# A change to a kernel

A Trainium2 kernel in raw Bass. Each change is traced through the code before it is run; then its result is given, and at the end why.

## The inputs

From the reference program:

~~~python
D_MODEL = 1024
BATCH = 1
SEQ = 1024
DEPTH = 2
DEC_BATCH = 8
DEC_SEQ = 1
PAST_LEN = 4096
PAGE_SIZE = 128
HEAD_DIM = 64
ROT_DIM = HEAD_DIM // 4
ROPE_THETA = 500000.0
DILATED_GROUPS = ((128, 1), (512, 4), (2048, 16))
N_GROUPS_A = len(DILATED_GROUPS)
N_HEADS_A = D_MODEL // HEAD_DIM
N_HEADS_B = D_MODEL // HEAD_DIM
N_KV_HEADS_B = 2
GQA_B = N_HEADS_B // N_KV_HEADS_B
WINDOW_B = 128
BLOCK_B = 128
D_FF = 2816
CONV_W = 3
N_MIXERS = 2
N_LAYERS_A = (DEPTH + 1) // 2
N_LAYERS_B = DEPTH // 2
ALPHA = (2.0 * DEPTH) ** 0.25
BETA = (8.0 * DEPTH) ** -0.25
LN_EPS = 1e-5
NEG_INF = -1e30
SCALE = 1.0 / math.sqrt(HEAD_DIM)
kernel_name = "hybrid_dilated_swa_sink_convffn_step"
~~~

The reference program's inputs, by name, type and shape:

~~~text
x_prompt: float32 [1, 1024, 1024]
x_sample: float32 [8, 1, 1024]
cache_a1: float32 [1, 8, 2, 128, 16, 64]
cache_a2: float32 [1, 8, 2, 512, 16, 64]
cache_a3: float32 [1, 8, 2, 2048, 16, 64]
cache_b: float32 [1, 8, 2, 128, 2, 64]
state_ffn: float32 [2, 8, 2, 2816]
w_qkv_a: float32 [1, 1024, 9216]
w_o_a: float32 [1, 1024, 1024]
w_qkv_b: float32 [1, 1024, 1280]
b_qkv_b: float32 [1, 1280]
sinks_b: float32 [1, 16]
w_o_b: float32 [1, 1024, 1024]
b_o_b: float32 [1, 1024]
w_up: float32 [2, 1024, 5632]
conv_w: float32 [2, 3, 2816]
conv_b: float32 [2, 2816]
w_down: float32 [2, 2816, 1024]
ln_g: float32 [2, 2, 1024]
ln_b: float32 [2, 2, 1024]
~~~

## The kernel

This version passes the check below. Parts that the changes do not touch are left out, as marked.

~~~python
import math
from contextlib import ExitStack
import numpy as np
import concourse.bass as bass
from concourse import mybir
F32 = mybir.dt.float32
F32R = mybir.dt.float32r
ALU = mybir.AluOpType
ACT = mybir.ActivationFunctionType
AX_X = mybir.AxisListType.X
P = 128
D = 1024
SEQ = 1024
NS = 8
T = SEQ + NS
PAST = 4096
HD = 64
# ... lines 18 to 21 left out
NG = len(GROUPS)
# ... lines 23 to 31 left out
PAIRS = NH // 2
QT = SEQ // P
FT = DFF // P
CHUNKS = ((0, 352), (352, 352), (704, T - 704))
NCH = len(CHUNKS)
CW = 352
KEYS = 128
def f32(ap):
    return ap.bitcast(F32)
def need(eng, sem, count):
    if isinstance(count, int) and count <= 0:
        return
    eng.wait_ge(sem, count)
def need_apart(eng, sem, count, steps):
    need(eng, sem, count)
# ... lines 47 to 61 left out
def product(pe, out, w_hi, w_lo, x_hi, x_lo, first, last):
    pe.matmul(out, w_hi, x_hi, start=first, stop=False)
    pe.matmul(out, w_hi, x_lo, start=False, stop=False)
    return pe.matmul(out, w_lo, x_hi, start=False, stop=last)
# ... lines 66 to 71 left out
def class_major(ap, g):
    return ap.rearrange("p (i c) -> p c i", c=DIL[g])
def class_tiles(ap, g):
    return ap.rearrange("p (c i) -> p c i", c=DIL[g])
# ... lines 76 to 95 left out
def mixer_a(nc, x_hi, x_lo, dram, s_roll):
    ctx = ExitStack()
    sems = []
    with ctx:
        def sb(name, shape, dt=F32):
            return ctx.enter_context(nc.sbuf_tensor("a_" + name, shape, dt))
        def ps(name):
            return ctx.enter_context(nc.psum_tensor("a_" + name, [P, 512], F32))
        def sem(name):
            return semaphore(nc, "a_" + name, sems)
        raw = sb("raw", [P, 2, KT, P])
        v_hi = sb("v_hi", [P, QT, P], F32R)
        v_lo = sb("v_lo", [P, QT, P], F32R)
        vt = sb("vt", [P, T])
# ... lines 110 to 112 left out
        mask3 = sb("mask3", [P, P])
        ident = sb("ident", [P, P])
        ev = sb("ev", [P, 2, CW])
        rot = sb("rot", [P, CW])
        qp = sb("qp", [P, 2, CW])
        sp = sb("sp", [P, 2, 2, 2, 2 * P])
# ... lines 119 to 144 stand in the diff
        pt_bank = [ps(f"probsT{i}") for i in range(2)]
        pv_bank = ps("pv")
        x_bank = ps("vT_factors")
        s_const, s_xhi, s_xlo, s_sel = (sem(x) for x in ("const", "xhi", "xlo", "selr"))
# ... lines 149 to 155 stand in the diff
            sem(x) for x in ("scores", "masked", "probs", "ptr", "pthi", "ptlo", "pv", "oev"))
        s_sttr, s_stcp, s_stout, s_srin, s_dve, s_dd, s_mw, s_f, s_fb, s_fbm, s_fbr, s_oout = (
            sem(x) for x in ("sttr", "stcp", "stout", "srin", "dve", "dd", "mw", "f", "fb", "fbm", "fbr", "oout"))
        s_dcon, s_dvs, s_lden, s_ddiag, s_qz, s_gz, s_qbd, s_key, s_val = (
            sem("d_" + x) for x in ("con", "vs", "last_den", "diag", "qz", "gz", "qbd", "key", "val"))
        s_dmin, s_dexp, s_dstep, s_dnorm, s_dtr, s_dpts, s_dn, s_dfin, s_dpn, s_dom, s_dot = (
            sem("d_" + x) for x in ("min", "exp", "step", "norm", "tr", "pts", "dn", "fin", "pn", "om", "ot"))
        ring = [raw[:, 0]] + [units_kv[:, k] for k in (0, 2, 1, 3, 4, 5, 6, 7)]
        RD = len(ring)
        d_in = [sem(f"d_unit{i}") for i in range(RD)]
# ... lines 166 to 171 left out
        probs = vt[:, 0:2 * NG * (KEYS + 1)].rearrange("p (h c) -> p h c", h=2)
# ... lines 173 to 195 left out
            return divmod(i, NG)
        def merged(i, s):
            q, g = pair_group(i)
            if not 0 <= i < NI or q == 0 or g == 0 or s < 2:
                return None
            return q, 4 * (g - 1) + 2 * (s - 2)
# ... lines 202 to 207 stand in the diff
        def send_stats(queue, q):
            need(queue, s_stcp, q)
            need(queue, s_f, q - 1)
            queue.dma_start(dram["st_scr"], stT[:, :]).then_inc(s_stout, 16)
        def fetch_stats(queue, q, arrived, *which):
            need(queue, s_stout, q * 16)
            for w in which:
                src = dram["st_scr"][w * 48:(w + 1) * 48, :].rearrange("(g h j) i -> g (h j i)", g=NG, h=2)
                queue.dma_start(sr[:, w, 0, :], src[0].rearrange("(r i) -> r i", i=P)).then_inc(arrived, 16)
                for h in range(2):
                    row = src[1, h * SEQ:(h + 1) * SEQ].rearrange("(c b j i) -> b j c i", c=4, b=2, i=32)
                    for b in range(2):
                        queue.dma_start(
                            sr[8 * h + 4 * b:8 * h + 4 * b + 4, w, 1, :].rearrange("j (c i) -> j c i", c=4),
                            row[b]).then_inc(arrived, 16)
                    row = src[2, h * SEQ:(h + 1) * SEQ].rearrange("(c j i) -> j c i", c=16, i=8)
                    queue.dma_start(sr[8 * h:8 * h + 8, w, 2, :].rearrange("j (c i) -> j c i", c=16),
                                   row).then_inc(arrived, 16)
        def store_merged(queue, p):
            need(queue, s_fbr, 8 * (p + 1))
            queue.dma_start(dram["o_scr"][p * P:(p + 1) * P, 0:SEQ], o[:, p % 2, 0, 0:SEQ]).then_inc(s_oout, 16)
        ctx.callback(clear, nc, sems)
        block = ctx.enter_context(nc.Block())
        @block.sync
        def _(sp_e):
# ... lines 233 to 235 left out
            load_block(0)
            for i in range(6):
                sp_e.dma_start(o[:, i // NG, i % NG, :], dram["xT"][i * P:(i + 1) * P, :]).then_inc(x_in[i], 16)
            load_block(1)
            for i in range(6, KT):
                sp_e.wait_ge(s_xlo, i - 5)
# ... lines 242 to 248 stand in the diff
                for dst, src in pieces[2 * u:2 * u + 2]:
                    sp_e.dma_start(dst, src).then_inc(s_roll, 16)
            def load_unit(i):
                kind, g, b = units[i]
                slot = i % RD
                if i < RD:
                    sem_of, count = ((s_wlo, NB - 1), (s_gemm, 3 * (NB - 1)), (s_gemm, 3 * (NB - 1)), (s_gemm, 3 * NB),
                                     (s_gemm, 3 * NB))[i] if i < 5 else (s_scores, 4 * (NU - SUPER))
# ... lines 257 to 266 left out
            def store_turned(i1, r):
                q1, g1 = pair_group(i1)
# ... lines 269 to 273 left out
            def body(u, i, s):
                q, g = pair_group(i)
                if attends(u):
                    roll(u)
                    if s == 0:
                        need(sp_e, s_evac, 9 * (i + 1))
                        sp_e.dma_start(dram["vT"][g][q * P:(q + 1) * P, :], vt[:, :]).then_inc(s_vout, 16)
# ... lines 281 to 304 left out
            sp_e.dma_start(dram["o_scr"].rearrange("(m p) s -> p m s", p=P)[:, :, SEQ:T], ot).then_inc(s_oout, 16)
# ... lines 306 to 310 left out
        def _(act):
            def split_w(b):
                act.wait_ge(w_in[b % 2], 16 * (b // 2 + 1))
                need(act, s_gemm, 3 * (b - 1))
                act.copy(w_hi[:, b % 2], raw[:, b % 2]).then_inc(s_whi, 1)
            split_w(0)
            for i in range(KT):
                act.wait_ge(x_in[i], 16)
                act.copy(x_hi[:, i, :], o[:, (i % 6) // NG, i % NG, :]).then_inc(s_xhi, 1)
            def copy_stats(q):
                need(act, s_sttr, q)
                need(act, s_stout, 16 * (q - 1))
                act.copy(stT[:, :], x_bank[0:96, 0:P]).then_inc(s_stcp, 1)
            def weigh(q):
                need(act, s_dd, q)
                act.activation(mw[:, :, :], dd[:, :, :], ACT.Exp).then_inc(s_mw, 1)
            def exponentials(u):
                i, s = divmod(u, SUPER)
                q, g = pair_group(i)
                for j in range(2):
                    w0 = first_key(u, j)
# ... lines 332 to 337 left out
            def evacuate_o(u):
# ... lines 339 to 343 left out
                for h in range(2):
                    rows = slice(HD * h, HD * h + HD)
# ... lines 346 to 348 left out
            def high_probs(u):
                need(act, s_pv, 2 * u)
                for j in range(2):
                    c0 = 2 * first_key(u, j)
                    need(act, s_ptr, 2 * u + j + 1)
                    act.copy(pt_hi[:, j, c0:], pt_bank[j][:, c0:]).then_inc(s_pthi, 1)
            def high_v(u, i, s):
                need(act, s_vtr, 2 * i + s + 1)
                need(act, s_pv, 2 * (u - 1))
                act.copy(v_hi[:, 4 * s:4 * s + 4, :].rearrange("p a b -> p (a b)"), x_bank[:, :]).then_inc(s_vhi, 1)
            def high_turned(i1, r):
                g1 = i1 % NG
                off, width = CHUNKS[r % 3]
                n = min(width, SEQ - off)
                need(act, s_qp, 6 * i1 + r + 1)
# ... lines 364 to 371 stand in the diff
                if c < 6:
                    need(act, s_qp, 6 * i1 + c - 1)
# ... lines 374 to 380 stand in the diff
                    act.copy(ev[:, c % 2, 0:width], bank[:, 0:width]).then_inc(s_evac, 1)
                elif c < 6:
                    act.mul(ev[:, c % 2, 0:width], bank[:, 0:width], -SCALE).then_inc(s_evac, 1)
                else:
                    n = min(width, SEQ - off)
                    if n < width:
                        act.copy(vt[:, SEQ:T], bank[:, n:width])
                    a, b = off // DIL[g1], (off + n) // DIL[g1]
                    act.copy(class_tiles(vt[:, 0:SEQ], g1)[:, :, a:b], class_major(bank[:, 0:n], g1)).then_inc(s_evac, 1)
# ... lines 390 to 422 left out
            for half in range(2):
                for g in range(NG):
                    act.wait_ge(s_dtr, half * NG + g + 1)
                    act.copy(pts[:, half, g, :], (pv_bank, gb[0])[(half * NG + g) % 2][:, 0:P]).then_inc(s_dpts, 1)
# ... lines 427 to 429 left out
        def _(pool):
            def split_w(b):
                pool.wait_ge(s_whi, b + 1)
                pool.tensor_tensor(w_lo[:, b % 2], raw[:, b % 2], f32(w_hi[:, b % 2]), ALU.subtract).then_inc(s_wlo, 1)
            def turn(i1, r):
                g1, k = i1 % NG, 6 * i1 + r
                off, width = CHUNKS[r % 3]
# ... lines 437 to 442 stand in the diff
                need(pool, s_t1, k + 1)
                need(pool, s_t2, k + 1)
                pool.tensor_tensor(qp[:, r % 2, 0:width], rot[:, 0:width], qp[:, r % 2, 0:width],
                                   ALU.add).then_inc(s_qp, 1)
# ... lines 447 to 455 stand in the diff
                    split_w(3 * (i + 1) + SPLIT_AT[s])
                if i == -1 and s == 0:
                    pool.wait_ge(s_const, 16 * 6)
                if projects(i):
                    for r in TURNED_AT[s]:
                        turn(i + 1, r)
# ... lines 462 to 464 left out
            pool.wait_ge(s_t2, 6 * NI)
            pool.memset(qbd[0], 0.0).then_inc(s_qz, 1)
            pool.wait_ge(s_t1, 6 * NI)
            pool.memset(qbd[1], 0.0).then_inc(s_qz, 1)
            pool.wait_ge(s_kqhi, 6 * NI)
            pool.wait_ge(s_qz, NG)
            for g in range(NG):
                for h in range(2):
                    rows = slice(HD * h, HD * h + HD)
                    dst = qbd[g][rows].rearrange("r b m c -> r b (m c)")[:, :, h:h + 18 * (PAIRS - 1) + 1:18]
                    last = pool.tensor_copy(dst, qs[rows, g].rearrange("r m s -> r s m"))
            last.then_inc(s_qbd, 1)
            pool.wait_ge(s_qp, 6 * NI)
            for dst, name in ((sel_h, "sel_h"), (sel_b, "sel_b"), (own, "own")):
                pool.dma_start(dst, dram[name]).then_inc(s_dcon, 16)
            pool.wait_ge(s_vout, 16 * NI)
            for g in range(NG):
                pool.dma_start(vs[:, g], dram["vT"][g].rearrange("(m p) s -> p m s", p=P)[:, :, SEQ:T]).then_inc(s_dvs, 16)
            fetch_stats(pool, PAIRS, s_lden, 1)
        @block.vector
        def _(dve):
            swap = [i ^ (ROT // 2) if i < ROT else i for i in range(32)]
            for i in range(KT):
                dve.wait_ge(s_xhi, i + 1)
# ... lines 489 to 495 stand in the diff
                return ap if g == 0 else ap.rearrange("r (i c) -> r i c", c=DIL[g])
            def step(q, idx, ins):
                ins.then_inc(s_dve, 1)
                need(dve, s_dve, q * 8 + (idx + 1 - 8))
            def differences(q):
                need(dve, s_srin, min(q * (16 * 14), (PAIRS - 1) * 16 * 14 + 16 * 7))
                nm, idx = sr[:, 0], 0
                step(q, 0, dve.tensor_tensor(plain(mt[:, :], 1), plain(nm[:, 0, :], 1), natural(nm, 1), ALU.min))
                step(q, 1, dve.tensor_tensor(plain(mt[:, :], 2), plain(mt[:, :], 2), natural(nm, 2), ALU.min))
                for g in range(NG):
                    last = dve.tensor_tensor(plain(dd[:, g, :], g), plain(mt[:, :], g), natural(nm, g), ALU.subtract)
                last.then_inc(s_dd, 1)
            def factors(q):
# ... lines 509 to 511 left out
                den = sr[:, 1]
                for g in range(NG):
                    last = dve.tensor_tensor(plain(dd[:, g, :], g), plain(mw[:, g, :], g), natural(den, g), ALU.mult)
                step(q, 2, last)
                step(q, 3, dve.tensor_tensor(mt[:, :], dd[:, 0, :], dd[:, 1, :], ALU.add))
                step(q, 4, dve.tensor_tensor(mt[:, :], mt[:, :], dd[:, 2, :], ALU.add))
                step(q, 5, dve.reciprocal(mt[:, :], mt[:, :]))
                for g in range(NG):
                    last = dve.tensor_tensor(fw[:, g, :], mw[:, g, :], mt[:, :], ALU.mult)
                step(q, 6, last)
                need(dve, s_fb, 8 * (q - 1))
                step(q, 7, dve.tensor_copy(f_hi[:, :, :], fw[:, :, :]))
                dve.tensor_tensor(f_lo[:, :, :], fw[:, :, :], f32(f_hi[:, :, :]), ALU.subtract).then_inc(s_f, 1)
            def merge_tile(q, j):
                p, k = q - 1, 8 * (q - 1) + j
                if j == 0:
# ... lines 528 to 538 stand in the diff
                need(dve, s_ptr, 2 * (u - 1))
                for j in range(2):
                    w0 = first_key(u, j)
                    for h in range(2):
                        c = g * 16 + h * 8 + 2 * s + j
                        mk = mask3[:, :] if g == 2 else mask[:, w0:]
                        need(dve, s_scores, 4 * u + 3 + h)
                        dve.tensor_tensor_reduce(out=sp[:, u % 2, j, h, w0:],
                                                 in0=s_bank[h][:, 2 * P * j + w0:2 * P * (j + 1)], in1=mk,
                                                 scale=1.0, scalar=3.0e38, op0=ALU.add, op1=ALU.min,
                                                 accum_out=st[:, q % 2, c:c + 1]).then_inc(s_masked, 1)
            def low_probs(u):
                for j in range(2):
                    c0 = 2 * first_key(u, j)
                    need(dve, s_pthi, 2 * u + j + 1)
                    dve.tensor_tensor(pt_lo[:, j, c0:], pt_bank[j][:, c0:], f32(pt_hi[:, j, c0:]),
                                      ALU.subtract).then_inc(s_ptlo, 1)
            def low_v(i, s):
                need(dve, s_vhi, 2 * i + s + 1)
                dve.tensor_tensor(v_lo[:, 4 * s:4 * s + 4, :].rearrange("p a b -> p (a b)"), x_bank[:, :],
                                  f32(v_hi[:, 4 * s:4 * s + 4, :].rearrange("p a b -> p (a b)")),
                                  ALU.subtract).then_inc(s_vlo, 1)
            def turn(i1, r):
# ... lines 562 to 565 left out
                dve.stream_shuffle(rot[:, 0:width], ev[:, r % 2, 0:width], mask=swap).then_inc(s_shuf, 1)
                need(dve, s_shuf, k + 1)
                dve.tensor_tensor(rot[:, 0:width], rot[:, 0:width], sin[:, off:off + width], ALU.mult).then_inc(s_t1, 1)
# ... lines 569 to 597 left out
            def smallest(half):
                dve.wait_ge(s_dcon, 48)
                dve.wait_ge(s_key, fours - 1 + half)
                dve.tensor_reduce(nmx[:, half:half + 1], key_bank[half][:, 0:NG * kc], op=ALU.min,
                                  axis=AX_X).then_inc(s_dmin, 1)
            def normalise(half):
# ... lines 604 to 606 left out
                dve.tensor_scalar(probs[:, half, :], probs[:, half, :], den[:, col], None, ALU.mult).then_inc(s_dnorm, 1)
# ... lines 608 to 648 left out
            dve.tensor_tensor(ot, pv_bank[:, 0:PAIRS * NS].rearrange("p (m s) -> p m s", m=PAIRS), ot2,
                              ALU.add).then_inc(s_dot, 1)
        @block.tensor
        def _(pe):
            def stats_transpose(q):
                need(pe, s_probs, 4 * NG * SUPER * q)
                need(pe, s_vlo, 2 * min(NG * q + 1, NI))
                need(pe, s_fbm, 8 * (q - 1))
                pe.transpose(x_bank[0:96, 0:P], st[:, (q - 1) % 2, :], ident[:, :]).then_inc(s_sttr, 1)
            def spread_factors(q, j):
                if j == 0:
                    need(pe, s_f, q)
# ... lines 661 to 685 stand in the diff
                if s in (0, 2):
                    need(pe, s_vlo, 2 * i + 1 + s // 2)
                for j in range(2):
                    need(pe, s_ptlo, 2 * u + j + 1)
                    b0 = first_key(u, j) // P
                    for b in range(b0, 2):
                        kt = 2 * s + j - 1 + b
                        cols = slice(b * 2 * P, (b + 1) * 2 * P)
                        last = product(pe, pv_bank[:, 2 * P * j:2 * P * (j + 1)], v_hi[:, kt, :], v_lo[:, kt, :],
# ... lines 695 to 780 left out
            def value_four(n):
# ... lines 782 to 789 left out
                for x in range(2):
                    for j in range(4):
                        rows = slice(32 * j, 32 * j + 32)
# ... lines 793 to 796 left out
            def spread_own():
                pe.wait_ge(s_dn, 1)
                for half in range(2):
                    for g in range(NG):
                        dst = gb[1][:, g * PAIRS * NS:(g + 1) * PAIRS * NS].rearrange("p (m s) -> p m s", s=NS)
                        last = pe.matmul(dst[:, :, 4 * half:4 * half + 4], sel_h, dn[:, half, g], start=True, stop=True)
                last.then_inc(s_dfin, 1)
            def gather_heads(half):
                pe.wait_ge(s_dom, half + 1)
                dst = pv_bank[:, 0:PAIRS * NS].rearrange("p (m s) -> p m s", s=NS)
# ... lines 807 to 860 left out
        for what, k, at in NORM:
            if norm_block(stage, what, at) == b:
                yield stage, what, k
def trunk(nc, x_hi, x_lo, dram, layer):
# ... lines 865 to 868 left out
    with ctx:
        def sb(name, shape, dt=F32):
            return ctx.enter_context(nc.sbuf_tensor(f"t{layer}_" + name, shape, dt))
        def sem(name):
            return semaphore(nc, f"t{layer}_" + name, sems)
# ... lines 874 to 896 left out
        s_const, s_bias, s_ohi, s_olo, s_set = (sem(x) for x in ("const", "bias", "ohi", "olo", "set"))
        o_in = [sem(f"o_in{i}") for i in range(4)]
        w_in = [sem(f"w_in{i}") for i in range(RING)]
        s_whi, s_blk = sem("whi"), sem("blk")
        s_wlo = [sem("wlo_pool"), sem("wlo_dve")]
        s_ze, s_zx, s_z, s_add = (sem(x) for x in ("ze", "zx", "z", "add"))
        s_gev, s_hist, s_save, s_cv, s_conv, s_silu, s_mul, s_hhi, s_hlo = (
            sem(x) for x in ("gev", "hist", "save", "cv", "conv", "silu", "mul", "hhi", "hlo"))
        s_mean, s_zc, s_sq, s_red, s_var, s_sd, s_rstd, s_norm, s_xhi, s_y, s_yodd, s_ln, s_out = (
            sem(x) for x in ("mean", "zc", "sq", "red", "var", "sd", "rstd", "norm", "xhi", "y", "yodd", "lnd", "out"))
# ... lines 907 to 943 left out
        def _(sp):
# ... lines 945 to 966 left out
            for b in range(1, N_BLOCKS):
                kind, c, m, j = slots[b]
                load_w(b)
                if b == 3:
                    for dst, name in ((state[:, :, :, :], "state"), (taps[:, :, :], "taps"), (ln[:, :, :, :], "ln")):
                        sp.dma_start(dst, dram[name][layer]).then_inc(s_const, 16)
# ... lines 973 to 992 left out
        def _(act):
            def split(b):
# ... lines 995 to 997 left out
                act.copy(w_hi[:, b % RING, cols], raw[:, b % RING, cols]).then_inc(s_whi, 1)
            def split_o(c, q):
                src, hi, _ = o_part(c, q)
                act.wait_ge(o_in[q], 16 * (c + 1))
                act.copy(hi, src).then_inc(s_ohi, 1)
            def evacuate_z(b, kind, c, m):
# ... lines 1004 to 1009 left out
                else:
                    act.copy(zt[:, zi % 3, 0:n], z_bank[m % 2][:, 0:n]).then_inc(s_ze, 1)
# ... lines 1012 to 1015 left out
            def high_h(c, m):
                n = CHUNKS[c][1]
                act.wait_ge(s_mul, unit(c, m) + 1)
                act.copy(h_hi[:, m, 0:n], acc[:, unit(c, m) % 3, 0:n]).then_inc(s_hhi, 1)
            def gate_rows(b, c, m):
# ... lines 1021 to 1024 left out
                act.copy(gbuf[:, m % 2, 2:2 + n], g_bank[m % 2][:, 0:n]).then_inc(s_gev, 1)
# ... lines 1026 to 1094 left out
        def _(pool):
# ... lines 1096 to 1103 left out
            def add_z(kind, c, m):
# ... lines 1105 to 1113 left out
                first = z[:, zp, 0, 0:n] if m == 1 else sums[:, 0:n]
# ... lines 1115 to 1120 left out
            def norm(stage, what, k):
                n, zp, part = CHUNKS[stage % NCH][1], stage % 2, stage // NCH
# ... lines 1123 to 1168 left out
        def _(dve):
# ... lines 1170 to 1174 left out
            def split_o(c, q):
                src, hi, lo = o_part(c, q)
                dve.wait_ge(s_ohi, 4 * c + q + 1)
                dve.tensor_tensor(lo, src, f32(hi), ALU.subtract).then_inc(s_olo, 1)
            def residual(kind, c, m):
                zi, (off, n) = z_index(kind, c, m), CHUNKS[c]
                stage = stage_of(kind, c)
                dst = z[:, stage % 2, m, 0:n]
# ... lines 1183 to 1300 left out
        def _(pe):
# ... lines 1302 to 1323 left out
            def multiply(b):
                kind, c, m, j = slots[b]
                n, nk, wp = CHUNKS[c][1], pieces(b), b % RING
                first, last_block = kind != "d" or j == 0, kind != "d" or j == 2
# ... lines 1328 to 1354 left out
def mixer_b(nc, x_hi, x_lo, dram):
    ctx = ExitStack()
    sems = []
    with ctx:
        def sb(name, shape, dt=F32):
            return ctx.enter_context(nc.sbuf_tensor("b_" + name, shape, dt))
        def ps(name):
            return ctx.enter_context(nc.psum_tensor("b_" + name, [P, 512], F32))
        def sem(name):
            return semaphore(nc, "b_" + name, sems)
# ... lines 1365 to 1370 left out
        q_lo = sb("q_lo", [P, 2, SEQ], F32R)
        v_hi = sb("v_hi", [P, NKV_B, QT, 2, HD], F32R)
        v_lo = sb("v_lo", [P, NKV_B, QT, 2, HD], F32R)
        vt = sb("vt", [P, T])
# ... lines 1375 to 1381 left out
        t2 = sb("t2", [P, CW])
        qp = sb("qp", [P, 2, CW])
# ... lines 1384 to 1418 left out
        s_bank = [ps(f"scores{h}") for h in range(2)]
# ... lines 1420 to 1422 left out
        s_const, s_prep = sem("const"), sem("prep")
        w_in = [sem("w_in0"), sem("w_in1")]
        s_whi, s_wlo, s_gemm, s_evac = (sem(x) for x in ("whi", "wlo", "gemm", "evac"))
        s_shuf, s_t1, s_t2, s_qp, s_rhi, s_rlo = (sem(x) for x in ("shuf", "t1", "t2", "qp", "rhi", "rlo"))
# ... lines 1427 to 1461 left out
        def _(sp_e):
# ... lines 1463 to 1465 left out
            def store(r):
                off, width = CHUNKS[r % 3]
                need(sp_e, s_qp, r + 1)
                if r < 6:
                    rows = slice(HD * (r // 3), HD * (r // 3) + HD)
# ... lines 1471 to 1521 left out
        def _(act):
# ... lines 1523 to 1538 left out
            def high(r):
                off, width = CHUNKS[r % 3]
                n = min(width, SEQ - off)
                dst = k_hi[:, r // 3, off:off + n] if r < 6 else q_hi[:, r // 3 % 2, off:off + n]
# ... lines 1543 to 1545 left out
                elif r % 3 == 2:
                    m = r // 3 - 2
                    act.wait_ge(s_dz, 2)
                    for h in range(2):
                        rows = slice(HD * h, HD * h + HD)
# ... lines 1551 to 1558 left out
            def evacuate_o(s):
# ... lines 1560 to 1563 left out
                for h in range(2):
                    rows = slice(64 * h, 64 * h + 64)
# ... lines 1566 to 1568 left out
            def exponentials(s):
                need(act, s_min, s + 1)
                for i in range(2):
                    w0 = first_key(s, i)
# ... lines 1573 to 1621 left out
        def _(pool):
            def rotate(r):
# ... lines 1624 to 1626 left out
                pool.tensor_tensor(t2[:, 0:width], ev[:, r % 2, 0:width], cos[:, off:off + width],
                                   ALU.mult).then_inc(s_t2, 1)
# ... lines 1629 to 1632 left out
                pool.tensor_tensor(qp[:, r % 2, 0:width], rot[:, 0:width], t2[:, 0:width], ALU.add).then_inc(s_qp, 1)
            def low(r):
# ... lines 1635 to 1638 left out
                hi, lo = (k_hi[:, r // 3], k_lo[:, r // 3]) if r < 6 else (q_hi[:, r // 3 % 2], q_lo[:, r // 3 % 2])
                pool.tensor_tensor(lo[:, off:off + n], qp[:, r % 2, 0:n], f32(hi[:, off:off + n]),
                                   ALU.subtract).then_inc(s_rlo, 1)
            pool.memset(probs[:, :, :], 0.0).then_inc(s_dz, 1)
            pool.memset(qbd[:, :, :, :], 0.0).then_inc(s_dz, 1)
            pool.wait_ge(s_const, 16 * 6)
# ... lines 1645 to 1647 left out
            for u in range(2):
                need(pool, s_vev, u + 1)
                for kv in range(NKV_B):
                    src = vraw[:, :, kv, :].unsqueeze(2).broadcast_to((P, 4, 2, HD))
                    hi, lo = v_hi[:, kv, 4 * u:4 * u + 4], v_lo[:, kv, 4 * u:4 * u + 4]
                    pool.tensor_copy(hi, src).then_inc(s_vhi, 1)
                    need(pool, s_vhi, 2 * u + kv + 1)
                    pool.tensor_tensor(lo, src, f32(hi), ALU.subtract).then_inc(s_vlo, 1)
# ... lines 1656 to 1665 left out
        def _(dve):
            swap = [i ^ (ROT // 2) if i < ROT else i for i in range(32)]
            def split(b):
                need(dve, s_whi, b + 1)
                dve.tensor_tensor(w_lo[:, b % 2], raw[:, b % 2], f32(w_hi[:, b % 2]), ALU.subtract).then_inc(s_wlo, 1)
            def rotate(r):
# ... lines 1672 to 1675 left out
                dve.stream_shuffle(rot[:, 0:width], ev[:, r % 2, 0:width], mask=swap).then_inc(s_shuf, 1)
                need(dve, s_shuf, r + 1)
                dve.tensor_tensor(rot[:, 0:width], rot[:, 0:width], sin[:, off:off + width], ALU.mult).then_inc(s_t1, 1)
            def mask_scores(s):
                n, j = divmod(s, PER)
                need(dve, s_ptr, 2 * (s - 2))
                for i in range(2):
                    w0 = first_key(s, i)
# ... lines 1684 to 1693 left out
                dve.tensor_tensor(ts[:, s % 3], nm[:, s % 3], sink, ALU.subtract).then_inc(s_shift, 1)
            def invert(s):
                need(dve, s_probs, 4 * s + 4)
                need(dve, s_es, s + 1)
                dve.tensor_tensor(den[:, s % 3], den[:, s % 3], es[:, s % 3], ALU.add).then_inc(s_den, 1)
# ... lines 1699 to 1701 left out
                for i in range(2):
                    w0 = first_key(s, i)
                    for h in range(2):
                        dve.tensor_scalar(sp[:, s % 3, i, h, w0:], sp[:, s % 3, i, h, w0:],
                                          rden[:, s % 3, i, h:h + 1], None, ALU.mult).then_inc(s_normed, 1)
            def low_probs(s):
                for i in range(2):
                    c0 = 2 * first_key(s, i)
                    need(dve, s_pthi, 2 * s + i + 1)
                    dve.tensor_tensor(pt_lo[:, s % 2, i, c0:], pt_bank[i][:, c0:], f32(pt_hi[:, s % 2, i, c0:]),
                                      ALU.subtract).then_inc(s_ptlo, 1)
            split(0)
            dve.wait_ge(s_const, 16 * 6)
            dve.tensor_scalar(nsink[:, :], nsink[:, :], -1.0, None, ALU.mult)
            dve.tensor_scalar(bias[:, 3:], bias[:, 3:], -SCALE, None, ALU.mult).then_inc(s_prep, 1)
# ... lines 1717 to 1729 left out
            def smallest():
# ... lines 1731 to 1736 left out
                dve.tensor_tensor(dts, nmx, sink[:, 0:1].broadcast_to((P, 2)), ALU.add).then_inc(s_dmin, 1)
# ... lines 1738 to 1750 left out
            def own_heads():
# ... lines 1752 to 1756 left out
                for half in range(2):
                    last = dve.tensor_reduce(om2[:, half, :], om[:, half].rearrange("p (k d) -> p d k", k=NKV_B), op=ALU.add,
                                             axis=AX_X)
# ... lines 1760 to 1768 left out
            def finish_samples():
                dve.wait_ge(s_dfin, 1)
                src = gemm_bank[:, PAIRS * NS:2 * PAIRS * NS].rearrange("p (m s) -> p m s", s=NS)
                dve.tensor_tensor(ot[:, :, :], src, ot2[:, :, :], ALU.add).then_inc(s_dot, 1)
# ... lines 1773 to 1793 left out
        def _(pe):
# ... lines 1795 to 1805 left out
            def part(n, j):
# ... lines 1807 to 1819 left out
            def scores(s):
# ... lines 1821 to 1824 left out
                for i in range(2):
                    t, w0 = 2 * j + i, first_key(s, i)
                    for h in range(2):
                        rows = slice(64 * h, 64 * h + 64)
                        qc, kc = slice(t * P, (t + 1) * P), slice((t - 1) * P + w0, (t + 1) * P)
                        product(pe, s_bank[h][:, 2 * P * i + w0:2 * P * (i + 1)],
                                q_hi[rows, n % 2, qc], q_lo[rows, n % 2, qc],
                                k_hi[rows, kv, kc], k_lo[rows, kv, kc], True, True).then_inc(s_scores, 1)
# ... lines 1833 to 1879 left out
            def value_products():
                pe.wait_ge(s_dpts, 1)
                pe.wait_ge(s_dn, 1)
                for half in range(2):
                    for j in range(4):
                        rows = slice(32 * j, 32 * j + 32)
                        pe.matmul(gemm_bank[rows, 2 * P + half * P:3 * P + half * P], pts[:, half, rows], vb[:, 4 * half + j, :],
                                  start=True, stop=True, tile_position=(0, 32 * j))
                dst = gemm_bank[:, 0:PAIRS * NS].rearrange("p (m s) -> p m s", s=NS)
# ... lines 1889 to 1891 left out
            def gather_heads():
                pe.wait_ge(s_dom, 1)
                dst = gemm_bank[:, PAIRS * NS:2 * PAIRS * NS].rearrange("p (m s) -> p m s", s=NS)
                for half in range(2):
                    for x in range(2):
                        rows = slice(HD * x, HD * x + HD)
# ... lines 1898 to 1901 left out
            pe.wait_ge(s_const, 16 * 6)
# ... lines 1903 to 1927 left out
def roll_pieces(dram, it):
    pieces = []
    for g, rows in ((2, 8), (1, 1), (0, 1), (3, 1)):
        src, dst = (dram["cache_b"], dram["roll_b"]) if g == 3 else (dram[f"cache{g}"], dram[f"roll{g}"])
# ... lines 1932 to 1945 left out
def build(nc, dram):
    x_hi = nc.alloc_sbuf_tensor("x_hi", [P, KT, T], F32R)
    x_lo = nc.alloc_sbuf_tensor("x_lo", [P, KT, T], F32R)
# ... lines 1949 to 1959 left out
def shape_constants():
    f = np.float32
    pos = np.concatenate([np.arange(SEQ), np.full(NS, PAST)]).astype(f)
# ... lines 1963 to 1965 left out
    cos, sin = np.ones((P, T), f), np.zeros((P, T), f)
    half = ROT // 2
    for h in (0, HD):
        cos[h:h + half], cos[h + half:h + ROT] = c, c
        sin[h:h + half], sin[h + half:h + ROT] = -s, s
    i, q = np.arange(P)[:, None], np.arange(P)[None, :]
    big = f(BIG)
    cur = np.where(q <= i, f(0), big)
    out = dict(
        cos=cos, sin=sin, ident=np.eye(P, dtype=f),
# ... lines 1976 to 1985 stand in the diff
    out["diag1"] = ((np.arange(P)[None] // HD == (h // GQA_B)[:, None]) & real[:, None]).astype(f)
    out["sel_b"] = ((b4[:, None] == np.arange(4)) & real[:, None]).astype(f)
    out["sel_h"] = ((h[:, None] % 2 == np.arange(P)[None] // HD) & real[:, None]).astype(f)
    pairs, seqs = np.arange(PAIRS)[None, :, None], np.arange(4)[None, None, :]
    own = lambda want: ((b4[:, None, None] == seqs) & want & real[:, None, None]).astype(f)
# ... lines 1991 to 1993 left out
def weight_blocks(w):
    k, n = w.shape
    return w.reshape(k // P, P, n // P, P).transpose(2, 1, 0, 3).reshape(n // P, P, k)
def feature_tiles(v):
    return np.moveaxis(v.reshape(v.shape[:-1] + (-1, P)), (-1, -2), (0, 1))
# ... lines 1999 to 2035 left out
def kernel(**inputs):
# ... lines 2037 to 2040 left out
    dram = {k: nc.dram_tensor(k, v.shape, F32, kind="ExternalInput").ap() for k, v in ins.items()}
    dram.update({k: nc.dram_tensor(k, s, F32, kind="ExternalOutput").ap() for k, s in OUTPUTS.items()})
    dram.update({k: nc.dram_tensor(k, s, F32, kind="Internal").ap() for k, s in SCRATCH.items()})
# ... lines 2044 to 2060 left out
    return tuple(np.ascontiguousarray(x) for x in outs)
~~~

## The check

Each version is built for the chip and then run in the instruction-level simulator with its race detector on. The run must end, and the outputs must be finite and agree with the reference within bounds. A version can fail by a data race, a semaphore race, a deadlock, NaN or inf, wrong values, a read of memory that it has not written, or a refusal by the build. The simulator fills memory that was never written with NaN and refuses most reads of bytes that still belong to an earlier tile.

## Change 1, to the kernel above

~~~diff
--- before.py
+++ after.py
@@ -119,26 +119,29 @@
         pt_hi = sb("pt_hi", [P, 2, 4 * P], F32R)
         pt_lo = sb("pt_lo", [P, 2, 4 * P], F32R)
         o = sb("o", [P, 2, NG, T])
-        fbm = sb("fbm", [P, NG, P])
         st = sb("st", [P, 2, 96])
         stT = sb("stT", [96, P])
-        sr = sb("sr", [16, 2, NG, P])
-        mt = sb("mt", [16, P])
-        dd = sb("dd", [16, NG, P])
-        mw = sb("mw", [16, NG, P])
-        fw = dd
         qs, ks = (sb(name, [P, NG, PAIRS, NS]) for name in ("qs", "ks"))
-        f_hi = sb("f_hi", [16, NG, P], F32R)
-        f_lo = sb("f_lo", [16, NG, P], F32R)
-        sel = sb("sel", [16, QT, P], F32R)
-        kq_hi, kq_lo = [None, sb("kq_hi1", [P, 2, SEQ], F32R)], [None, sb("kq_lo1", [P, 2, SEQ], F32R)]
+        with ExitStack() as upper:
+            f_both, sel = (upper.enter_context(nc.sbuf_tensor("a_" + name, shape, F32R)) for name, shape in (
+                ("f_both", [48, NG, P]), ("sel", [48, QT, P])))
+        f_hi, f_lo = f_both[0:16], f_both[32:48]
+        below = sb("below", [P, (2 * NG + QT) * P])
+        def small_rows(first, n, shape):
+            return below[64:80, first * P:(first + n) * P].rearrange(shape, g=NG, t=P)
+        sr = small_rows(0, 2 * NG, "r (w g t) -> r w g t")
+        dd, mw = (small_rows(k * NG, NG, "r (g t) -> r g t") for k in (2, 3))
+        mt = below[64:80, 4 * NG * P:(4 * NG + 1) * P]
+        fw = below[0:16, (NG + QT) * P:(2 * NG + QT) * P].rearrange("r (g t) -> r g t", g=NG)
+        q_lo = [sb(f"q_lo{i}", [P, SEQ], F32R) for i in range(2)]
+        k_both, q_twice = [None, sb("k_both1", [P, 2, SEQ], F32R)], [None, sb("q_twice1", [P, 2, SEQ], F32R)]
         with ExitStack() as lent:
             def sb_lent(name, shape):
                 return lent.enter_context(nc.sbuf_tensor("a_" + name, shape, F32R))
             w_hi = sb_lent("w_hi", [P, 2, KT, P])
             w_lo = sb_lent("w_lo", [P, 2, KT, P])
-            kq_hi[0] = sb_lent("kq_hi0", [P, 2, SEQ])
-            kq_lo[0] = sb_lent("kq_lo0", [P, 2, SEQ])
+            k_both[0] = sb_lent("k_both0", [P, 2, SEQ])
+            q_twice[0] = sb_lent("q_twice0", [P, 2, SEQ])
         units_kv = sb("units_kv", [P, 8, KT, P])
         gb = [ps(f"gemm{i}") for i in range(2)]
         s_bank = [ps(f"scores{i}") for i in range(2)]
@@ -149,7 +152,8 @@
         x_in = [sem(f"x_in{i}") for i in range(KT)]
         w_in = [sem("w_in0"), sem("w_in1")]
         s_whi, s_wlo, s_gemm, s_evac = (sem(x) for x in ("whi", "wlo", "gemm", "evac"))
-        s_shuf, s_t1, s_t2, s_qp, s_kqhi, s_kqlo = (sem(x) for x in ("shuf", "t1", "t2", "qp", "kqhi", "kqlo"))
+        s_shuf, s_t1, s_t2, s_qp, s_kqhi, s_kqlo, s_qtwo, s_fadd = (
+            sem(x) for x in ("shuf", "t1", "t2", "qp", "kqhi", "kqlo", "qtwo", "fadd"))
         kq_out = [sem("kq_out0"), sem("kq_out1")]
         s_vout, s_vtr, s_vhi, s_vlo = (sem(x) for x in ("vout", "vtr", "vhi", "vlo"))
         s_scores, s_masked, s_probs, s_ptr, s_pthi, s_ptlo, s_pv, s_oev = (
@@ -202,6 +206,10 @@
         def stats_due(i, s):
             q, g = pair_group(i)
             return q if 0 <= i < NI and q > 0 and g == 0 and s == 2 else None
+        def own_half(h):
+            return slice(HD * h, HD * h + HD)
+        def other_half(h):
+            return own_half(1 - h)
         def first_key(u, j):
             i, s = divmod(u, SUPER)
             return (1 - blocks_before(i % NG, 2 * s + j)) * P
@@ -242,7 +250,7 @@
                 sp_e.dma_start(o[:, 0, i - 6, :], dram["xT"][i * P:(i + 1) * P, :]).then_inc(x_in[i], 16)
             for dst, name in ((cos, "cos"), (sin, "sin"), (mask, "mask_a"), (mask3, "mask_c"), (ident, "ident")):
                 sp_e.dma_start(dst[:, :], dram[name]).then_inc(s_const, 16)
-            sp_e.dma_start(vt[0:16, 0:QT * P], dram["sel"]).then_inc(s_const, 16)
+            sp_e.dma_start(vt[0:48, 0:QT * P], dram["sel"]).then_inc(s_const, 16)
             load_block(2)
             pieces = [piece for it in range(4) for piece in roll_pieces(dram, it)]
             def roll(u):
@@ -364,8 +372,16 @@
                 a, b = off // DIL[g1], (off + n) // DIL[g1]
                 if r % 3 == 2:
                     act.copy((ks, qs)[r // 3][:, g1, i1 // NG, :], qp[:, r % 2, n:width])
-                act.copy(class_tiles(kq_hi[i1 % 2][:, r // 3, :], g1)[:, :, a:b],
-                         class_major(qp[:, r % 2, 0:n], g1)).then_inc(s_kqhi, 1)
+                dst = (k_both, q_twice)[r // 3][i1 % 2]
+                for h in range(2):
+                    last = act.copy(class_tiles(dst[own_half(h), h, :], g1)[:, :, a:b],
+                                    class_major(qp[own_half(h), r % 2, 0:n], g1))
+                last.then_inc(s_kqhi, 1)
+                if r >= 3:
+                    for h in range(2):
+                        last = act.copy(class_tiles(dst[other_half(h), h, :], g1)[:, :, a:b],
+                                        class_major(qp[own_half(h), r % 2, 0:n], g1))
+                    last.then_inc(s_qtwo, 1)
             def evacuate(i1, c):
                 g1 = i1 % NG
                 off, width = CHUNKS[c % 3]
@@ -374,7 +390,7 @@
                 elif c == 6:
                     need(act, s_vout, 16 * i1)
                     if i1 == 0:
-                        act.wait_ge(s_sel, 1)
+                        act.wait_ge(s_sel, 2)
                 need(act, s_gemm, 9 * i1 + c + 1)
                 bank = gb[(9 * i1 + c) % 2]
                 if c < 3:
@@ -437,6 +453,7 @@
                 n = min(width, SEQ - off)
                 need(pool, s_evac, 9 * i1 + r + 1)
                 need(pool, s_kqhi, k - 1)
+                need(pool, s_qtwo, 3 * i1 + (-1, 0, 0, 0, 0, 1)[r])
                 need(pool, kq_out[r % 2], (32, 16)[r % 2] * i1 + (0, 0, 16, 16, 32, 16)[r])
                 pool.tensor_tensor(qp[:, r % 2, 0:width], ev[:, r % 2, 0:width], cos[:, off:off + width],
                                    ALU.mult).then_inc(s_t2, 1)
@@ -447,9 +464,14 @@
                 need(pool, s_kqhi, k + 1)
                 need(pool, s_qp, k + 1)
                 a, b = off // DIL[g1], (off + n) // DIL[g1]
-                hi = class_tiles(kq_hi[i1 % 2][:, r // 3, :], g1)[:, :, a:b]
-                lo = class_tiles(kq_lo[i1 % 2][:, r // 3, :], g1)[:, :, a:b]
-                pool.tensor_tensor(lo, class_major(qp[:, r % 2, 0:n], g1), f32(hi), ALU.subtract).then_inc(s_kqlo, 1)
+                hi_of = (k_both, q_twice)[r // 3][i1 % 2]
+                for h in range(2):
+                    lo = k_both[i1 % 2][other_half(h), h, :] if r < 3 else q_lo[i1 % 2][own_half(h), :]
+                    last = pool.tensor_tensor(class_tiles(lo, g1)[:, :, a:b],
+                                              class_major(qp[own_half(h), r % 2, 0:n], g1),
+                                              f32(class_tiles(hi_of[own_half(h), h, :], g1)[:, :, a:b]), ALU.subtract)
+                last.then_inc(s_kqlo, 1)
+                need(pool, s_kqlo, k + 1)
             split_w(0)
             def body(u, i, s):
                 if s in SPLIT_AT and 3 * (i + 1) + SPLIT_AT[s] < NB:
@@ -489,7 +511,9 @@
                 dve.tensor_tensor(x_lo[:, i, :], o[:, (i % 6) // NG, i % NG, :], f32(x_hi[:, i, :]),
                                   ALU.subtract).then_inc(s_xlo, 1)
             dve.wait_ge(s_const, 16 * 6)
-            dve.tensor_copy(sel[:, :, :].rearrange("r j f -> r (j f)"), vt[0:16, 0:QT * P]).then_inc(s_sel, 1)
+            dve.tensor_copy(f_both[0:32, :, :].rearrange("r g t -> r (g t)"), vt[0:32, 0:NG * P]).then_inc(s_sel, 1)
+            dve.wait_ge(s_sel, 1)
+            dve.tensor_copy(sel[:, :, :].rearrange("r j f -> r (j f)"), vt[0:48, 0:QT * P]).then_inc(s_sel, 1)
             def natural(ap3, g):
                 return ap3[:, g, :] if g == 0 else ap3[:, g, :].rearrange("r (c i) -> r i c", c=DIL[g])
             def plain(ap, g):
@@ -528,11 +552,13 @@
                     need(dve, s_oev, NG * SUPER * q)
                 need(dve, s_fb, k + 1)
                 need(dve, s_fbr, k)
-                dve.tensor_tensor(fbm[:, :, :], x_bank[:, 0:NG * P].rearrange("p (g t) -> p g t", g=NG),
-                                  o[:, p % 2, :, j * P:(j + 1) * P], ALU.mult).then_inc(s_fbm, 1)
+                weighed = o[:, p % 2, :, j * P:(j + 1) * P]
+                dve.tensor_tensor(weighed, x_bank[:, 0:NG * P].rearrange("p (g t) -> p g t", g=NG), weighed,
+                                  ALU.mult).then_inc(s_fbm, 1)
                 need(dve, s_fbm, k + 1)
-                dve.tensor_reduce(o[:, p % 2, 0, j * P:(j + 1) * P], fbm[:, :, :].rearrange("p g t -> p t g"),
-                                  op=ALU.add, axis=AX_X).then_inc(s_fbr, 1)
+                dve.tensor_tensor(weighed[:, 0, :], weighed[:, 0, :], weighed[:, 1, :], ALU.add).then_inc(s_fadd, 1)
+                need(dve, s_fadd, k + 1)
+                dve.tensor_tensor(weighed[:, 0, :], weighed[:, 0, :], weighed[:, 2, :], ALU.add).then_inc(s_fbr, 1)
             def mask_scores(u):
                 i, s = divmod(u, SUPER)
                 q, g = pair_group(i)
@@ -661,25 +687,25 @@
                 if j in (0, 4):
                     need(pe, s_vlo, 2 * min(NG * q + 2 + j // 4, NI))
                 need(pe, s_fbm, 8 * (q - 1) + j)
-                rhs = [x[:, :, :].rearrange("r g t -> r (g t)") for x in (f_hi, f_lo)]
-                pe.matmul(x_bank[:, 0:NG * P], sel[:, j, :], rhs[0], start=True, stop=False)
-                pe.matmul(x_bank[:, 0:NG * P], sel[:, j, :], rhs[1], start=False, stop=True).then_inc(s_fb, 1)
+                pe.matmul(x_bank[:, 0:NG * P], sel[:, j, :], f_both[:, :, :].rearrange("r g t -> r (g t)"), start=True,
+                          stop=True).then_inc(s_fb, 1)
             def scores(u):
                 i, s = divmod(u, SUPER)
                 if s == 0:
                     need(pe, s_kqlo, 6 * (i + 1))
+                    need(pe, s_qtwo, 3 * (i + 1))
                 if u == 0:
                     pe.wait_ge(s_const, 16 * 6)
                 need(pe, s_masked, 4 * u)
                 for j in range(2):
                     t, w0 = 2 * s + j, first_key(u, j)
                     for h in range(2):
-                        rows = slice(HD * h, HD * h + HD)
+                        rows = own_half(h)
                         q_cols, k_cols = slice(t * P, (t + 1) * P), slice((t - 1) * P + w0, (t + 1) * P)
-                        product(pe, s_bank[h][:, 2 * P * j + w0:2 * P * (j + 1)],
-                                kq_hi[i % 2][rows, 1, q_cols], kq_lo[i % 2][rows, 1, q_cols],
-                                kq_hi[i % 2][rows, 0, k_cols], kq_lo[i % 2][rows, 0, k_cols],
-                                True, True).then_inc(s_scores, 1)
+                        out = s_bank[h][:, 2 * P * j + w0:2 * P * (j + 1)]
+                        pe.matmul(out, q_twice[i % 2][:, h, q_cols], k_both[i % 2][:, h, k_cols], start=True, stop=False)
+                        pe.matmul(out, q_lo[i % 2][rows, q_cols], k_both[i % 2][rows, h, k_cols], start=False,
+                                  stop=True).then_inc(s_scores, 1)
             def weigh_values(u):
                 i, s = divmod(u, SUPER)
                 need(pe, s_oev, u)
@@ -1976,10 +2002,11 @@
         mask_a=np.concatenate([np.where(q >= i, f(0), big), cur], 1).astype(f),
         mask_b=np.concatenate([np.where(q > i, f(0), big), cur], 1).astype(f),
         mask_c=np.where((q <= i) & (q // HD == i // HD), f(0), big).astype(f))
-    sel = np.zeros((2 * QT, QT, P), f)
+    sel = np.zeros((48, QT, P), f)
     for r in range(2 * QT):
-        sel[r, r % QT, HD * (r // QT):HD * (r // QT) + HD] = 1
-    out["sel"] = sel.reshape(2 * QT, QT * P)
+        for part in (0, 32):
+            sel[part + r, r % QT, HD * (r // QT):HD * (r // QT) + HD] = 1
+    out["sel"] = sel.reshape(48, QT * P)
     row = np.arange(P)
     h, b4, real = row % 32, row // 32, row % 32 < NH
     out["diag0"] = ((np.arange(D)[None] // HD == h[:, None]) & real[:, None]).astype(f)
~~~

### Trace

1. The hunks in order.
- Allocation: `fbm` goes. `f_both` [48,3,128] and `sel` [48,8,128] (F32R) are allocated inside `upper`, which closes at once. `below` [128,1792] F32 follows and holds `sr`, `dd`, `mw`, `mt` (partitions 64:80) and `fw` (0:16). `q_lo`, `k_both`, `q_twice` replace `kq_hi`, `kq_lo`.
- Semaphores `s_qtwo`, `s_fadd` are new.
- Helpers `own_half`, `other_half`.
- The `sel` DMA fills `vt[0:48, 0:1024]`.
- `high_turned` copies per half, with a shifted second copy for q, and increments `s_qtwo`.
- `evacuate` waits `s_sel` 2.
- Pool `turn` waits `s_qtwo`.
- Pool's low parts are written per half, then a wait on `s_kqlo`.
- DVE primes `f_both[0:32]`, then fills `sel`.
- `merge_tile` works in place in `o` with two adds.
- PE: one factor matmul, two score matmuls, a wait on `s_qtwo`.
- The host `sel` has 48 rows.

2. Layout of `below`. It is allocated right after `upper` is freed, the pattern of `units_kv` after `lent`. Per partition `f_both` takes 3·128·4 = 1536 B and `sel` 4096 B, together 5632 B, on partitions 0:48. `below` takes 14·128·4 = 7168 B. Does any view of `below` land on live bytes of `f_both` or `sel`? The views at partitions 64:80 are outside 0:48. `fw` spans columns 11·128 to 14·128, bytes 5632 to 7168, which start where the two end if `below` starts at the address of `f_both`. The allocator's placement is not printed. With that placement the bytes are disjoint.

3. The views on partitions 64:80, in units of 128 columns. `small_rows(0, 6)` gives `sr` columns 0 to 6, split w=2, g=3, t=128. `dd` is `small_rows(6, 3)`, columns 6 to 9. `mw` is `small_rows(9, 3)`, columns 9 to 12. `mt` is 12 to 13. All are disjoint and within 14. `fetch_stats` slices `sr[8*h+4*b : …]` relative to the view, partitions 64 to 79, and a DMA writes them before `need(dve, s_srin, …)`.

4. Operand start partitions in `differences` and `factors`. `mt`, `nm`, `dd`, `mw`, `den` all start at 64, so each pair of SBUF inputs agrees. `fw = mw*mt` reads at 64 and writes at 0, with 16 partitions. `f_hi` copies `fw`, 0 to 0. `f_lo = fw − f_hi` reads two inputs at 0 and writes at 32. The Trainium skill, "VectorE: DVE Perf Modes", states that the back end refuses differing start partitions among the SBUF inputs of `tensor_tensor`. The inputs match here and only outputs shift. `fw` is no longer `dd`. It is written before `step(q, 6)`, and its earlier read incremented `s_f`, many waited steps back.

5. Who writes `f_both[16:32]`, which the matmul now reads? The priming copy writes rows 0:32 from `vt[0:32, 0:384]` after `dve.wait_ge(s_const, 96)`. Host rows 16 to 31 are zero. Rows 0:16 come from `f_hi` and rows 32:48 from `f_lo`, both before `need(pe, s_f, q)`. The product `sel[0:48]ᵀ·f_both` gives hi + 0 + lo, since host rows 32+r repeat rows r. `act.wait_ge(s_sel, 2)` keeps `vt` intact until both copies have finished. PE's order after the `sel` copy runs through `s_f`, raised later on DVE after waited steps. Nothing unwritten is read.

6. The score arithmetic. `k_both[:, h]` holds hi on `own_half(h)` and lo on `other_half(h)`. `q_twice[:, h]` holds q-hi of head h on both halves. The first matmul (K=128) gives qhi·khi + qhi·klo. The second gives `q_lo[rows]`·`k_both[rows, h]` = qlo·khi. These are the three terms of `product`. `q_lo[own_half(h)]` is written for both h.

7. The two matmuls into `s_bank[h]` now use a 128-row tile and then a 64-row tile at row 64h. The Trainium skill, "PSUM — Partial Sum Buffer", warns that different row tiles of one tiling mode collide when writing one bank. The only 64-row tile that writes bank h is tile h, and the 128-row tile covers its rows, so the two share array rows. For a 128-row tile followed by a 64-row tile the Trainium skill does not say. This remains a risk, not a shown fault.

8. Counts of `s_qtwo`. It rises once for each of r = 3, 4, 5, three per i1. Pool's overwrite of `qp[:, r%2]` must follow the extra read made at k−2.
- r=0: the last reader is (i1−1, r=4), count 3(i1−1)+2 = 3·i1−1, which matches −1.
- r=1: (i1−1, r=5), count 3·i1, which matches 0.
- r=2, 3, 4: the readers are r=0, 1, 2, with no extra copy.
- r=5: r=3, count 3·i1+1, which matches 1.

For i1=0 the values are −1, 0, 0, 0, 0, 1. For i1=23, r=5, the value is 70 of 72. Each increment comes from the same `high_turned` call as the `s_kqhi` count k−1 already awaited, or from an earlier one, so no cycle is added. PE's `3*(i+1)` covers all three chunks.

9. Completion of the paired copies on ACT. Only `last` carries the increment, on a strict FIFO queue, and the copies write different partitions. Pool reads `hi_of[own_half(h), h]` after `need(pool, s_kqhi, k + 1)`, while ACT writes `other_half` of `q_twice`, which is disjoint. The guard against overwriting the buffers while `scores` of i1−2 still reads them is in left-out lines. The parity `i1 % 2` is unchanged.

10. Pool's low part for r<3. It reads `qp[own_half(h)]` and the hi part on the same partitions and writes `other_half(h)`: for h=0, partitions 0:64 go to 64:128. The Trainium skill, "GPSIMD Engine Reference", states that core k serves partitions 16k to 16k+15 and that consecutive Pool instructions are no barrier between cores. The two h instructions write disjoint bytes and neither reads the other's output. `need(pool, s_kqlo, k + 1)` holds the next `turn` until the last is done, and that instruction count is one per k. The increment sits on h=1 only, so the completion of h=0 rests on queue order. Whether a Pool output may start 64 partitions from its inputs, the Trainium skill does not say. Both inputs share a start partition.

11. `merge_tile`. The multiply has one PSUM input and works in place on `o`. `need(dve, s_fbm, k + 1)` precedes the first add, and `need(dve, s_fadd, k + 1)` the second. For q=1, j=0 the counts are 1 and 1, and for the last tile 64 and 64. The sum lands in g=0, which `store_merged` reads after `s_fbr`. New writes to g=1 and g=2 precede `s_fbm`, and the last read of g=2 carries `s_fbr`. The waits by which `evacuate_o` reuses `o[:, p%2]` are left out. The old reads of g=1, 2 ended at `s_fbm`, so a wait on that count alone would now be short. The printed lines do not show such a wait.

12. Space, per partition. Each parity had 16 KiB and now has 8+8+4 = 20 KiB, so 8192 B more. `lent` is unchanged at 32 KiB. Removed: `fbm` 1536, `sr` 3072, `mt` 512, `dd`, `mw`, `f_hi`, `f_lo` 6144, `sel` 4096, in total 15360. Added: 7168. The net is 8192 + 7168 − 15360 = 0, provided `below` overlays `upper`.

13. Weighing. No printed line shows a certain fault: the counts agree, every new read has a writer, and space is neutral. The possible faults, in the order met, are a refusal of the shifted Pool output (step 10), a bank conflict from mixed tiles (step 7), and a short wait on `o` (step 11). The riskiest new access is Pool's cross-half write into `k_both`, closed by `need(pool, s_kqlo, k + 1)` and PE's `need(pe, s_kqlo, 6 * (i + 1))`. The forecast is a pass, with a race as the likeliest alternative.

Verdict before the run: it passes the check (chance of passing: 57 in 100).

### Result

The version passed the check.

## Why change 1 passed

A near version failed with a data race:

~~~text
RaceCondition: Serialization hazard (Pool instruction with Q7 core 0 reading SBUF partitions 64-79 then Pool instruction with Q7 core 4 reading SBUF partitions 64-79): the earlier instruction is Pool instruction #24 and engine Pool is only synchronized with Pool instructions through #22 when the current instruction issues; two Q7 cores both reading, or both writing, the same 16 SBUF partitions at the same time can corrupt data and hang the Pool engine (seen on trn2 hardware). Make the Pool engine wait for the earlier instruction's completion before it issues the current one.
Earlier instruction:
[cut]
~~~

From that version to this one:

~~~diff
--- before.py
+++ after.py
@@ -153,6 +153,6 @@
         w_in = [sem("w_in0"), sem("w_in1")]
         s_whi, s_wlo, s_gemm, s_evac = (sem(x) for x in ("whi", "wlo", "gemm", "evac"))
-        s_shuf, s_t1, s_t2, s_qp, s_kqhi, s_kqlo, s_qtwo = (
-            sem(x) for x in ("shuf", "t1", "t2", "qp", "kqhi", "kqlo", "qtwo"))
+        s_shuf, s_t1, s_t2, s_qp, s_kqhi, s_kqlo, s_qtwo, s_fadd = (
+            sem(x) for x in ("shuf", "t1", "t2", "qp", "kqhi", "kqlo", "qtwo", "fadd"))
         kq_out = [sem("kq_out0"), sem("kq_out1")]
         s_vout, s_vtr, s_vhi, s_vlo = (sem(x) for x in ("vout", "vtr", "vhi", "vlo"))
@@ -472,6 +472,5 @@
                                               f32(class_tiles(hi_of[own_half(h), h, :], g1)[:, :, a:b]), ALU.subtract)
                 last.then_inc(s_kqlo, 1)
-                if r < 3:
-                    need(pool, s_kqlo, k + 1)
+                need(pool, s_kqlo, k + 1)
             split_w(0)
             def body(u, i, s):
@@ -558,6 +557,7 @@
                                   ALU.mult).then_inc(s_fbm, 1)
                 need(dve, s_fbm, k + 1)
-                dve.tensor_reduce(o[:, p % 2, 0, j * P:(j + 1) * P], weighed.rearrange("p g t -> p t g"),
-                                  op=ALU.add, axis=AX_X).then_inc(s_fbr, 1)
+                dve.tensor_tensor(weighed[:, 0, :], weighed[:, 0, :], weighed[:, 1, :], ALU.add).then_inc(s_fadd, 1)
+                need(dve, s_fadd, k + 1)
+                dve.tensor_tensor(weighed[:, 0, :], weighed[:, 0, :], weighed[:, 2, :], ALU.add).then_inc(s_fbr, 1)
             def mask_scores(u):
                 i, s = divmod(u, SUPER)
~~~

The weakest place is Pool's split subtract in `turn`. The instruction for h=1 has both inputs on `own_half(1)`, partitions 64:128. Q7 cores are counted from the operand's start partition, so core 0 reads partitions 64-79. A full 128-partition Pool instruction reads the same partitions with core 4. The deciding rule comes from the message: two cores both reading, or both writing, the same 16 partitions at once can corrupt data and hang Pool, so the later instruction must wait for the earlier one. The Trainium skill, "GPSIMD Engine Reference", agrees that consecutive Pool instructions are no barrier between cores.

In the near version the wait stood under `if r < 3:`. For r = 3, 4, 5 nothing held Pool after the h=1 subtract. The message names core 0 and then core 4 on partitions 64-79, with instruction #24 not covered by a synchronisation that reached #22. The pair is likely the h=1 subtract of a q chunk and the next full-width instruction, the `ev`·`cos` multiply of the next `turn` or `split_w`.

The unconditional `need(pool, s_kqlo, k + 1)` follows `last.then_inc(s_kqlo, 1)` for all six r and closes this. The kernel before the change had no such hazard, because its subtract spanned all 128 partitions and each core kept its own 16.

The trace in hindsight. The forecast was right, with the right line but an incomplete cause. Step 10 named `need(pool, s_kqlo, k + 1)`, yet examined only r<3 and the shifted write. The wait also guards r = 3, 4, 5, where the hazard is two cores reading partitions 64-79. Step 10's "core k serves partitions 16k to 16k+15" is false for these operands: from start partition 64, core 0 serves 64-79. Step 13 named the cross-half write into `k_both` as the riskiest access, but the near version already waited there and failed on a read against a read. The counts in steps 2, 3, 8, 11 and 12 hold. Steps 2 and 12 assumed the placement of `below`. Steps 9 and 11 rested on left-out waits. The pass shows no refusal of the shifted Pool output, no reported bank conflict and no short wait on `o`; the chip is not run.

To carry over. When a change splits a 128-partition Pool instruction into halves, recount the Q7 cores from each operand's start partition. Check on every branch that a completion wait or an explicit drain separates it from the next Pool instruction in which another core also reads, or also writes, the same 16 partitions (both reading, or both writing), even where no data passes between them.
